# A change to a kernel

A Trainium2 kernel in raw Bass. Each change is traced through the code before it is run; then its result is given, and at the end why.

## The inputs

From the reference program:

~~~python
D_MODEL = 1024
BATCH = 1
SEQ = 512
DEPTH = 1
N_HEADS = 8
N_KV_HEADS = 2
HEAD_DIM = 64
Q_PER_KV = N_HEADS // N_KV_HEADS
ROT_DIM = HEAD_DIM // 4
ROPE_THETA = 500000.0
CMP_LEN = 32
CMP_STRIDE = 16
CMP_HIDDEN = 256
SLC_LEN = 64
SLC_TOPK = 16
WINDOW = 512
Q_BLOCK = 128
ATTN_WIDTH = N_HEADS * HEAD_DIM
KV_WIDTH = N_KV_HEADS * HEAD_DIM
SSM_WIDTH = 512
SSM_GROUP = 16
SSM_GROUPS = SSM_WIDTH // SSM_GROUP
SSM_STATE = 64
SSM_CHUNK = 128
D_FF = 2816
CONV_WIDTH = 3
EPS = 1e-6
NEG_INF = -1e30
FORCE_SCORE = 1e4
IN_SIZES = (ATTN_WIDTH, KV_WIDTH, KV_WIDTH, KV_WIDTH, KV_WIDTH, KV_WIDTH, KV_WIDTH,
            3 * N_HEADS, SSM_WIDTH, D_MODEL, D_MODEL)
IN_OFFSETS = tuple(int(v) for v in np.cumsum(IN_SIZES)[:-1])
D_IN = int(sum(IN_SIZES))
kernel_name = "hybrid_nsa_s5_convffn_block"
~~~

The reference program's inputs, by name, type and shape:

~~~text
x: float32 [1, 512, 1024]
positions: int32 [1, 512]
norm_mix: float32 [1, 1024]
w_in: float32 [1, 1024, 3864]
cmp_k_pe: float32 [1, 32, 64]
cmp_k_w1: float32 [1, 2048, 256]
cmp_k_w2: float32 [1, 256, 64]
cmp_v_pe: float32 [1, 32, 64]
cmp_v_w1: float32 [1, 2048, 256]
cmp_v_w2: float32 [1, 256, 64]
ssm_a_re: float32 [1, 32, 64]
ssm_a_im: float32 [1, 32, 64]
ssm_b_re: float32 [1, 32, 64, 16]
ssm_b_im: float32 [1, 32, 64, 16]
ssm_c_re: float32 [1, 32, 16, 64]
ssm_c_im: float32 [1, 32, 16, 64]
ssm_d: float32 [1, 512]
ssm_log_dt: float32 [1, 32]
ssm_w_glu: float32 [1, 512, 512]
w_proj_a: float32 [1, 512, 1024]
w_proj_b: float32 [1, 512, 1024]
w_out: float32 [1, 1024, 1024]
norm_ffn: float32 [1, 1024]
w_up: float32 [1, 1024, 5632]
conv_w: float32 [1, 3, 5632]
conv_b: float32 [1, 5632]
w_down: float32 [1, 2816, 1024]
norm_final: float32 [1024]
~~~

## The kernel

This version passes the check below. Parts that the changes do not touch are left out, as marked.

~~~python
from contextlib import ExitStack
import math
import numpy as np
import concourse.bass as bass
from concourse import mybir
from concourse.alu_op_type import AluOpType as ALU
ACT = mybir.ActivationFunctionType
F32 = mybir.dt.float32
F32R = mybir.dt.float32r
BF16 = mybir.dt.bfloat16
I32 = mybir.dt.int32
AX = mybir.AxisListType.X
P = 128
T = 512
D = 1024
KT = D // P
NQT = T // P
HD = 64
NKV = 2
REP = 4
NCMP = 31
NCP = 32
DFF = 2816
UPC = DFF // P
NSSM = 512
G = 32
GH = 16
NST = 64
TC = 8
NC = T // TC
NP = G // 2
HP = NP // 2
EPS = 1e-6
NEG = -1e30
RING = 4
TWO_PI = 2 * math.pi
# ... lines 37 to 39 left out
MAGIC = 1.5 * 2 ** 23
LN2H = float(np.float32(355.0 / 512.0))
LN2L = float(np.float32(math.log(2) - 355.0 / 512.0))
U_V = 0
U_KC, U_VC = 3, 4
U_U = 5
U_W1K = (9, 11, 13, 15)
U_W1V = (17, 19, 20, 22)
U_KSL, U_KWN = 10, 12
U_Q = (14, 16, 18, 21)
U_G = 23
U_GLU = 39
U_M = 41
U_O = 49
U_UP = 57
U_DN = 101
NU = 125
VN = 256 + 24
CST = {}
PRE = {}
LATE = {}
def _columns(table, names):
    at = 0
    for name, n in names:
        table[name] = (at, at + n)
        at += n
    return at
N_CST = _columns(CST, [("ident", P), ("perm", P), ("causal", P), ("cadd", NQT * 64), ("c01", NQT * 64),
                       ("freq", 1), ("eye16", GH)])
N_PRE = _columns(PRE, [("ldt", NP), ("are", NP), ("aim", NP), ("bre", NP * GH), ("bim", NP * GH),
                       ("cre", NP * GH), ("cim", NP * GH), ("w2k", 2 * HD), ("w2v", 2 * HD),
                       ("pek", 16), ("pev", 16), ("d", G)])
N_LATE = _columns(LATE, [("gmix", KT), ("gffn", KT), ("gfin", KT), ("cw", 2 * UPC * 3), ("cb", 2 * UPC)])
class Count:
    def __init__(self, eng, sem, start=0):
        self.eng, self.sem, self.n, self.reg, self.per, self.at = eng, sem, start, None, 0, 0
    def inc(self, ins):
        ins.then_inc(self.sem, 1)
        self.n += 1
        return ins
    def wait(self, back=0):
        value = self.n - back
        self.eng.wait_ge(self.sem, value if self.reg is None else self.reg * self.per + value)
    def step(self, ins):
        self.inc(ins)
        self.wait()
    def enter(self, reg, per):
        self.reg, self.per, self.at = reg, per, self.n
    def leave(self, times):
        assert self.n - self.at == self.per, (self.n - self.at, self.per)
        self.n = self.at + self.per * times
        self.reg = None
def build(nc, wst, xT, cst_d, pre_d, late_d, pos_d, outT):
    with ExitStack() as ctx:
        def at(name, shape, dt, offset):
            return nc.alloc_sbuf_tensor_at(name, shape, dt, offset=offset)
        def sem(name):
            return ctx.enter_context(nc.semaphore(name))
        K = 1024
# ... lines 99 to 108 left out
        epsc = at("epsc", [P, 1], F32, B0 + 101 * K + 512)
        R0 = B0 + 102 * K
        q32 = at("q32", [P, REP, T], F32, R0)
        ksh = at("ksh", [P, 2, NKV, T], F32R, R0 + 8 * K)
        ksl = at("ksl", [P, 2, NKV, T], F32R, R0 + 16 * K)
        vst = at("vst", [P, NQT, 2 * NKV, P], F32R, R0 + 24 * K)
        kch = at("kch", [P, NKV, NCP], F32R, R0 + 32 * K)
        kcl = at("kcl", [P, NKV, NCP], F32R, R0 + 32 * K + 256)
        vcs = at("vcs", [2 * NCP, NKV, P], F32R, R0 + 32 * K + 512)
        gt = at("gt", [P, NQT, 24], F32, R0 + 33 * K + 512)
        identb = at("identb", [P, P], BF16, R0 + 34 * K)
        maskb = at("maskb", [P, P], BF16, R0 + 34 * K + 256)
        R1 = R0 + 34 * K + 512
        pre = at("pre", [P, N_PRE], F32, R1)
        cosT = at("cosT", [P, T], F32, R1 + 6 * K)
        sinT = at("sinT", [P, T], F32, R1 + 8 * K)
        xr = at("xr", [P, 2, T], F32, R1 + 10 * K)
        rt = at("rt", [P, 2, T], F32, R1 + 14 * K)
        x2 = at("x2", [P, NKV, T], F32, R1 + 18 * K)
        fl32 = at("fl32", [P, 16, NKV, NCMP], F32, R1 + 26 * K)
        flh = at("flh", [P, 16, NKV, NCMP], F32R, R1 + 30 * K)
        fll = at("fll", [P, 16, NKV, NCMP], F32R, R1 + 34 * K)
        kcs = at("kcs", [P, NCMP], F32, R0 + 33 * K + 896)
        g32 = at("g32", [P, 2, NKV, NCMP], F32, R1 + 38 * K)
        sm = at("sm", [P, 32, NP], F32, R1 + 38 * K + 512)
        pw = at("pw", [P, 2, TC + 1, NP], F32, R1 + 40 * K + 512)
        bbar = at("bbar", [P, 2, NP, GH], F32, R1 + 24 * K)
        bb = at("bb", [P, 2, 2, NP, GH], F32, R1 + 42 * K - 256)
        ltab = at("ltab", [P, 2, HP, TC + 1, GH], F32, R1 + 46 * K - 256)
        ttab = at("ttab", [P, 2, HP, P], F32, R1 + 55 * K - 256)
        vre = at("vre", [P, 2, HP, NC], F32, R1 + 63 * K - 256)
        uin = at("uin", [P, 2 * HP, NC], F32, R1 + 67 * K + 256)
        rtab = at("rtab", [P, 2, HP, NC], F32, R1 + 18 * K)
        w2t = at("w2t", [P, 2, HP, P], F32, B0)
        ksb = at("ksb", [GH, 2 * HP, P], F32, B0)
        mtab = at("mtab", [P, 2 * HP, P], F32, B0 + 8 * K)
        atmp = at("atmp", [P, HP * (TC + 1) * GH], F32, R1 + 63 * K - 256)
        xs = at("xs", [P, 2, 2, HP, NC], F32, R1 + 55 * K - 256)
        ysb = at("ysb", [P, 2 * HP, NC], F32, R1 + 26 * K)
        uperm = at("uperm", [P, 2, TC, NC], F32, R1 + 10 * K)
        posi = at("posi", [P, T], I32, R1 + 22 * K)
        bank = [ctx.enter_context(nc.psum_tensor(f"bank{i}", [P, 512], F32)) for i in range(8)]
        u_scr = nc.dram_tensor("u_scr", (NSSM, TC, NC), F32, kind="Internal").ap()
        y_scr = nc.dram_tensor("y_scr", (NSSM, TC, NC), F32, kind="Internal").ap()
        def psum(i, *dims):
            v = bank[i][:]
            if not dims:
                return v
            n = int(np.prod(dims))
            names = "abcd"[:len(dims)]
            return v[:, 0:n].rearrange(f"p ({' '.join(names)}) -> p {' '.join(names)}",
                                       **dict(zip(names, dims)))
        def c(name, rows=slice(None)):
            return cst[rows, CST[name][0]:CST[name][1]]
        def pr(name, rows=slice(None)):
            return pre[rows, PRE[name][0]:PRE[name][1]]
        def lt(name):
            return late[:, LATE[name][0]:LATE[name][1]]
# ... lines 167 to 171 left out
        sq_ok, ss_ok = sem("sq_ok"), sem("ss_ok")
        var_ok, sd_ok = sem("var_ok"), sem("sd_ok")
        ones_ok, zero_ok = sem("ones_ok"), sem("zero_ok")
        h_ok, hh_ok, hl_ok = sem("h_ok"), sem("hh_ok"), sem("hl_ok")
        dve, act, pool = sem("dve"), sem("act"), sem("pool")
        ang_ok, trig_ok = sem("ang_ok"), sem("trig_ok")
        rope_ok = sem("rope_ok")
        bf_ok = sem("bf_ok")
        v_hi, v_lo = sem("v_hi"), sem("v_lo")
        out_ok = sem("out_ok")
        fl_ok, flh_ok, fll_ok = sem("fl_ok"), sem("flh_ok"), sem("fll_ok")
        gelu_ok = sem("gelu_ok")
        vc_ok = sem("vc_ok")
        cmp_ok, cmpe_ok = sem("cmp_ok"), sem("cmpe_ok")
        perm_ok, roped = sem("perm_ok"), sem("roped")
        kh_ok, kl_ok = sem("kh_ok"), sem("kl_ok")
        u_put = [sem(f"u_put{i}") for i in range(4)]
        u_get = sem("u_get")
        w2_ok, tr_ok, t_ok = sem("w2_ok"), sem("tr_ok"), sem("t_ok")
        l_ok, kk_ok, kse_ok, kd_ok = sem("l_ok"), sem("kk_ok"), sem("kse_ok"), sem("kd_ok")
        m_in = sem("m_in")
        vm_ok, ve_ok, xs_ok = sem("vm_ok"), sem("ve_ok"), sem("xs_ok")
        ym_ok, ye_ok, y_put, y_in = sem("ym_ok"), sem("ye_ok"), sem("y_put"), sem("y_in")
        FEAT = [U_KC, U_VC] + [U_U + i for i in range(4)]
        FEAT += [U_KSL, U_KWN] + list(U_Q)
        place = {u: n for n, u in enumerate(FEAT)}
        rope_place = {u: n for n, u in enumerate([U_KSL, U_KWN] + list(U_Q))}
        ROPE_CMP = 4
        P_AT = (0, 128, 384, 768)
        S_AT = ((2, 384), (3, 0), (2, 0), (1, 0))
        PT_AT = ((4, 0), (5, 0), (6, 0), (5, 384))
        PS_AT = (0, 512, 1024, 896)
        BANKS = ((3,), (2, 0), (1,))
        yah = at("yah", [P, REP, T], F32R, R1)
        yal = at("yal", [P, REP, T], F32R, R1 + 8 * K)
        qs = at("qs", [P, NKV, T], F32R, R1 + 16 * K)
        prob = at("prob", [P, 1280], F32, R1 + 20 * K)
# ... lines 209 to 216 left out
        pctl = at("pctl", [2 * NCP, T], F32R, B0 + 12 * K)
        nmx, sums, scale = small[:, 0:4], small[:, 4:8], small[:, 8:12]
        cmx, csum = small[:, 16:24], small[:, 24:32]
        signal = at("signal", [P, 8], F32, B0 + 101 * K + 576)
# ... lines 221 to 265 left out
        def tail_sync(sp):
            for o in range(KT):
                sp.wait_ge(fin_ok, o + 1)
                sp.dma_start(outT[:, o, :], x32[:, o]).then_inc(out_put, 16)
            sp.wait_ge(out_put, 16 * KT)
        def tail_pe(pe, ready, three):
            M = nc.tensor
# ... lines 273 to 279 left out
            with pe.Fori(0, REP, 1) as r:
                def gates_part(j, part):
                    s = (U_G + j) % RING
                    if part == 0:
                        pe.wait_ge(w_lo, r * 4 + (U_G + j + 1))
                        pe.wait_ge(g_ok, r * 4 + (j + 1))
                    for k in range(4 * part, 4 * part + 4):
                        ins = three(psum(0), wh[:, s, k], wl[:, s, k], hh[:, k], hl[:, k], k == 0, k == KT - 1)
                    if part:
                        ins.then_inc(w_used, 1)
# ... lines 290 to 325 left out
                def values_product(i):
# ... lines 327 to 336 left out
                    if b:
                        pe.wait_ge(pch_ok, r * 2 + 2)
                        pe.wait_ge(pcl_ok, r * 2 + 2)
                        M.matmul(psum(7), vcs[:, kv], pcth[:], start=False, stop=False)
                        M.matmul(psum(7), vcs[:, kv], pctl[:], start=False, stop=True).then_inc(o_ok, 1)
                gates_part(0, 0)
                scores(0)
# ... lines 344 to 400 left out
            pe.wait_ge(acc_ok, 1)
            M.matmul(psum(7), ones[:], acc[:], start=True, stop=True).then_inc(ss2_ok, 1)
            pe.wait_ge(glus_ok, 4)
            with pe.Fori(0, UPC // 2, 1) as b:
# ... lines 405 to 426 left out
            pe.wait_ge(acc_ok, 2)
            M.matmul(psum(7), ones[:], acc3[:], start=True, stop=True).then_inc(ss2_ok, 1)
        def tail_act(a, prep, c_hi):
            A = nc.scalar
# ... lines 431 to 433 left out
            def prep_next(base, j, reg, per):
                u = base + j + RING
                a.wait_ge(w_in[u % RING], reg * (16 * per // RING) + 16 * (u // RING + 1))
                a.wait_ge(w_used, reg * per + (u - RING + 1))
                A.activation(wh[:, u % RING], wf[:, u % RING], ACT.Copy).then_inc(w_hi, 1)
            with a.Fori(0, REP, 1) as r:
                def exps(i):
                    for n, tiles in enumerate(BANKS):
                        a.wait_ge(mx_ok, r * 12 + (3 * i + n + 1))
                        for t in tiles:
                            bk, at_ = S_AT[t]
                            w_ = P * (t + 1)
                            A.activation(prob[:, P_AT[t]:P_AT[t] + w_], psum(bk)[:, at_:at_ + w_], ACT.Exp,
                                         bias=nmx[:, t:t + 1], scale=1.0, accum_out=sums[:, t:t + 1]).then_inc(e_ok, 1)
                def his(i):
                    for n in range(3):
                        a.wait_ge(pt_ok, r * 12 + (3 * i + n + 1))
                        if i == 1 and n == 2:
                            for half in range(2):
                                A.activation(pcth[:, 256 * half:256 * half + 256],
                                             psum(6)[64 * half:64 * half + 64, 256:512], ACT.Copy).then_inc(pch_ok, 1)
                        w_ = 256 if n == 2 else 512
                        A.activation(pth[:, 512 * n:512 * n + w_], psum(4 + n)[:, 0:w_], ACT.Copy).then_inc(pth_ok, 1)
                def gate_raw(j):
                    prep_next(U_G, j, r, 4)
                    A.activation(graw[:, bass.ds(r * 4 + j, 1), :].rearrange("p a b -> p (a b)"), psum(0),
                                 ACT.Copy).then_inc(g_ok, 1)
                def out_lo(kv):
                    a.wait_ge(o_ok, r * 2 + (kv + 1))
                    a.wait_ge(o_free, r * 2 + (kv + 1))
                    A.activation(olo[0:HD], psum(7)[HD:P], ACT.Copy).then_inc(ol_ok, 1)
                for kv in range(NKV):
                    rows = slice(64 * kv, 64 * kv + 64)
# ... lines 467 to 488 left out
            for i in range(4):
                A.activation(yg[:, i].rearrange("p (c j) -> p j c", j=TC), yraw[:, i],
                             ACT.Gelu_apprx_tanh).then_inc(ygelu, 1)
                a.wait_ge(ygelu, i + 1)
                A.activation(ygh[:, i], yg[:, i], ACT.Copy).then_inc(ygh_ok, 1)
            def gate_sigmoids(blocks):
                for n in blocks:
                    A.activation(graw[:, n:n + KT + 1:KT, :], graw[:, n:n + KT + 1:KT, :],
                                 ACT.Sigmoid).then_inc(sg_ok, 1)
# ... lines 498 to 500 left out
            for n in range(4):
# ... lines 502 to 510 left out
                a.wait_ge(yb_ok, n + 1)
                A.activation(ybh[:, n], yb[:, n % 2], ACT.Copy).then_inc(ybh_ok, 1)
            gate_sigmoids(range(3, KT))
            with a.Fori(0, (U_UP - U_M) // RING, 1) as b:
# ... lines 515 to 518 left out
            with a.Fori(0, UPC // 2, 1) as b:
                for p_ in range(2):
# ... lines 521 to 525 left out
                    A.activation(gth[:, bass.ds(b * 2 + p_, 1), :].rearrange("p a b -> p (a b)"), sl[:],
                                 ACT.Copy).then_inc(gh_ok, 1)
            with a.Fori(0, (NU - U_DN - RING) // RING, 1) as b:
                for j in range(RING):
# ... lines 530 to 532 left out
        def tail_dve(v, own, tt, ts, stt):
            V = nc.vector
            v.wait_ge(ym_ok, 2)
            v.wait_ge(ye_ok, 4)
            def flat2(ap):
                return ap.rearrange("p a b -> p (a b)")
# ... lines 539 to 542 left out
            with v.Fori(0, REP, 1) as r:
                own.enter(r, 52)
                def maxima(i):
                    for n, tiles in enumerate(BANKS):
# ... lines 547 to 549 left out
                        for t in tiles:
                            bk, at_ = S_AT[t]
                            w_ = P * (t + 1)
                            own.inc(V.tensor_reduce(small[:, 36 + t:37 + t], psum(bk)[:, at_:at_ + w_], AX, ALU.max))
                        own.wait()
                        for m, t in enumerate(tiles):
                            ins = V.tensor_scalar(nmx[:, t:t + 1], small[:, 36 + t:37 + t], -1.0, None, ALU.mult)
# ... lines 557 to 573 left out
                def los(i):
                    for n in range(3):
                        v.wait_ge(pth_ok, r * 12 + (3 * i + n + 1))
                        cols = slice(512 * n, 512 * n + (256 if n == 2 else 512))
                        V.tensor_tensor(ptl[:, cols], psum(4 + n)[:, 0:cols.stop - cols.start],
                                        pth[:, cols].bitcast(F32), ALU.subtract).then_inc(ptl_ok, 1)
                    if i == 1:
                        v.wait_ge(pch_ok, r * 2 + 2)
                        for half in range(2):
                            cols = slice(256 * half, 256 * half + 256)
                            V.tensor_tensor(pctl[:, cols], psum(6)[64 * half:64 * half + 64, 256:512],
                                            pcth[:, cols].bitcast(F32), ALU.subtract).then_inc(pcl_ok, 1)
                def head_out(kv):
                    v.wait_ge(ol_ok, r * 2 + (kv + 1))
                    V.tensor_tensor(y32[64 * kv:64 * kv + 64], psum(7)[0:HD], olo[0:HD], ALU.add).then_inc(o_free, 1)
                def flat4(x_):
                    return x_[:].rearrange("p a b c -> p (a b c)")
# ... lines 591 to 598 left out
                own.step(V.tensor_reduce(cmx, pc8, AX, ALU.max))
                V.tensor_tensor(pc8, pc8, cmx.unsqueeze(2).to_broadcast([P, 8, NCP]), ALU.subtract).then_inc(cm_ok, 1)
                scaled(0)
                v.wait_ge(ec_ok, r + 1)
# ... lines 603 to 607 left out
                tt(c4, c4, gt[:, :, bass.ds(r * 2, 2)], ALU.mult)
                V.tensor_tensor(pc8, pc8, csum.unsqueeze(2).to_broadcast([P, 8, NCP]), ALU.mult).then_inc(pc_ok, 1)
                los(0)
                maxima(1)
# ... lines 612 to 635 left out
            with v.Fori(0, 2, 1) as b:
                own.enter(b, 12)
                for j in range(4):
# ... lines 639 to 641 left out
                    for i in range(2):
                        own.inc(V.tensor_tensor(mt[:, j % 2, i], psum(4 + 2 * (j % 2) + i),
                                                flat2(graw[:, bass.ds(b * 4 + (8 * i + j), 1), :]), ALU.mult))
                    own.wait()
                    V.tensor_tensor(mt[:, j % 2, 0], mt[:, j % 2, 0], mt[:, j % 2, 1], ALU.add).then_inc(mg_ok, 1)
                    v.wait_ge(mg_ok, b * 4 + (j + 3))
# ... lines 648 to 669 left out
            def inverse_rms(n, tmp):
                v.wait_ge(ss2_ok, n)
                V.tensor_scalar(tmp[:, 0], psum(7), 1.0 / D, EPS, ALU.mult, ALU.add).then_inc(var2_ok, 1)
                v.wait_ge(sd2_ok, n)
                own.step(V.reciprocal(rs[:], tmp[:, 1]))
                tt(tmp[:, 2], rs[:], rs[:], ALU.mult)
                tt(tmp[:, 2], tmp[:, 2], tmp[:, 0], ALU.mult)
                ts(tmp[:, 2], tmp[:, 2], -0.5, ALU.mult, 1.5, ALU.add)
                tt(rs[:], rs[:], tmp[:, 2], ALU.mult)
# ... lines 679 to 727 left out
            def load(u, s, back):
                if back is not None:
                    sp.wait_ge(w_lo, back)
                sp.dma_start(wf[:, s], wst[u]).then_inc(w_in[s], 16)
# ... lines 732 to 746 left out
            def split(s, hi, used):
                g.wait_ge(w_hi, hi)
                if used is not None:
                    g.wait_ge(w_used, used)
                nc.gpsimd.tensor_tensor(wl[:, s], wf[:, s], wh[:, s].bitcast(F32),
                                        ALU.subtract).then_inc(w_lo, 1)
# ... lines 753 to 762 left out
        def _(a):
# ... lines 764 to 769 left out
            def prep(u):
                a.wait_ge(w_in[u % RING], 16 * (u // RING + 1))
                if u >= RING:
                    a.wait_ge(w_used, u - RING + 1)
                c_hi.inc(nc.scalar.activation(wh[:, u % RING], wf[:, u % RING], ACT.Copy))
# ... lines 775 to 782 left out
            a.wait_ge(var_ok, 1)
            nc.scalar.activation(rt[:, 1], rt[:, 0], ACT.Sqrt).then_inc(sd_ok, 1)
            for k in range(KT):
                a.wait_ge(h_ok, k + 1)
                nc.scalar.activation(hh[:, k], x32[:, k], ACT.Copy).then_inc(hh_ok, 1)
            a.wait_ge(ang_ok, 1)
            for n in range(2):
                nc.scalar.activation(rt[:, n], rt[:, n], ACT.Sin).then_inc(trig_ok, 1)
            def values():
                a.wait_ge(w_used, 3)
                for t in range(NQT):
                    nc.scalar.activation(vst[:, t, :, 0:HD], psum(2 + t)[:, 0:256].rearrange("p (c d) -> p c d", d=HD),
                                         ACT.Copy)
                    nc.scalar.activation(gt[:, t, :], psum(2 + t)[:, 256:VN], ACT.Sigmoid).then_inc(v_hi, 1)
            def stack(n):
                if n:
                    a.wait_ge(fl_ok, 1)
                for kv in range(NKV):
                    src = psum(n % 2)[64 * kv:64 * kv + 64, :]
                    nc.scalar.activation(x2[0:64, kv, :], src, ACT.Copy)
                    ins = nc.scalar.activation(x2[64:128, kv, 0:T - 1], src[:, 1:T], ACT.Copy)
                c_out.inc(ins)
            def feature_done(u):
                a.wait_ge(w_used, u + 1)
            def u_block(i):
                n = place[U_U + i]
                if i >= 2:
                    a.wait_ge(u_put[i - 2], 16)
                c_out.step(nc.scalar.activation(uperm[:, i % 2], psum(n % 2)[:].rearrange("p (c j) -> p j c", j=TC),
                                                ACT.Copy))
                a.dma_start(u_scr[P * i:P * i + P], uperm[:, i % 2]).then_inc(u_put[i], 16)
            def rope_block(u):
                m = rope_place[u]
                if m < 2:
                    a.wait_ge(u_put[2 + m], 16)
                else:
                    a.wait_ge(roped, m - 1)
                c_out.inc(nc.scalar.activation(xr[:, m % 2], psum(place[u] % 2), ACT.Copy))
            def flat_hi(n):
                a.wait_ge(fl_ok, n + 1)
                if n:
                    a.wait_ge(w_used, U_W1K[3] + 1)
                nc.scalar.activation(flh[:], fl32[:], ACT.Copy).then_inc(flh_ok, 1)
            def keys(b):
                a.wait_ge(roped, b + 1)
                for kv in range(NKV):
                    for half in range(2):
                        ins = nc.scalar.activation(ksh[64 * half:64 * half + 64, b, kv, :],
                                                   rt[64 * kv:64 * kv + 64, 1, :], ACT.Copy)
                        ins.then_inc(kh_ok, 1)
            def u_load(hf):
                for i in range(2 * hf, 2 * hf + 2):
                    a.wait_ge(u_put[i], 16)
                if hf:
                    a.wait_ge(ym_ok, 1)
                for m in range(TC):
                    a.dma_start(uin[GH * m:GH * m + GH],
                                u_scr.rearrange("(g h) j c -> h j g c", h=GH)[:, TC - 1 - m, 16 * hf:16 * hf + 16, :]
                                ).then_inc(u_get, 16)
            def turned(n):
                a.wait_ge(tr_ok, n + 1)
                if n == 2:
                    a.wait_ge(ym_ok, 1)
                for i in range(2):
                    nc.scalar.activation(ttab[:, n % 2, 4 * i:4 * i + 4, :].rearrange("p a b -> p (a b)"),
                                         psum(3 + i), ACT.Copy).then_inc(t_ok, 1)
            def toeplitz(hf):
                a.wait_ge(kse_ok, hf + 1)
                if hf:
                    a.wait_ge(ym_ok, 1)
                else:
                    a.wait_ge(zero_ok, 4)
                for m in range(TC):
                    j = TC - 1 - m
                    a.dma_start(mtab[GH * m:GH * m + GH, :, GH * j:P],
                                ksb[:, :, 0:GH * (TC - j)]).then_inc(m_in, 16)
            def sums(hf):
                a.wait_ge(vm_ok, hf + 1)
                a.wait_ge(l_ok, hf + 1)
                for i in range(2):
                    nc.scalar.activation(vre[:, i].rearrange("p a b -> p (a b)"), psum(3 + i),
                                         ACT.Copy).then_inc(ve_ok, 1)
            def y_store(hf):
                a.wait_ge(ym_ok, hf + 1)
                if hf:
                    a.wait_ge(y_put, 16 * TC)
                else:
                    a.wait_ge(fll_ok, 2)
                for i in range(2):
                    ins = nc.scalar.activation(ysb[:, 8 * i:8 * i + 8, :].rearrange("p a b -> p (a b)"),
                                               psum(3 + i), ACT.Copy)
                    ins.then_inc(ye_ok, 1)
                a.wait_ge(ye_ok, 2 * hf + 2)
                for j in range(TC):
                    a.dma_start(y_scr.rearrange("(g h) j c -> h j g c", h=GH)[:, j, 16 * hf:16 * hf + 16, :],
                                ysb[GH * j:GH * j + GH]).then_inc(y_put, 16)
            def gelu(n):
                a.wait_ge(w_used, (U_W1V if n else U_W1K)[3] + 1)
                if n:
                    a.wait_ge(cmp_ok, 1)
                for i in range(2):
                    nc.scalar.activation(g32[:, i].rearrange("p a b -> p (a b)"), psum(6 + i)[:, 0:62],
                                         ACT.Gelu_apprx_tanh).then_inc(gelu_ok, 1)
            def kcmp_out():
                a.wait_ge(cmp_ok, 1)
                nc.scalar.activation(kcs[:], psum(5)[:, 0:NCMP], ACT.Copy).then_inc(cmpe_ok, 1)
            def kcmp_hi():
                a.wait_ge(roped, ROPE_CMP + 1)
                a.wait_ge(zero_ok, 3)
                for kv in range(NKV):
                    for half in range(2):
                        nc.scalar.activation(kch[64 * half:64 * half + 64, kv, 0:NCMP],
                                             rt[64 * kv:64 * kv + 64, 1, 0:NCMP], ACT.Copy).then_inc(kh_ok, 1)
            def vcmp_hi():
                a.wait_ge(cmp_ok, 2)
                a.wait_ge(zero_ok, 3)
                for kv in range(NKV):
                    nc.scalar.activation(vcs[NCP * kv:NCP * kv + NCMP, kv, 0:HD],
                                         psum(5)[NCP * kv:NCP * kv + NCMP, 0:HD], ACT.Copy).then_inc(cmpe_ok, 1)
            after = {
                2: [values],
                3: [lambda: stack(0), lambda: flat_hi(0)],
                4: [lambda: stack(1)],
                5: [lambda: u_block(0)], 6: [lambda: u_block(1)], 7: [lambda: u_block(2), lambda: u_load(0)],
                8: [lambda: u_block(3)],
                10: [lambda: rope_block(U_KSL)],
                12: [lambda: rope_block(U_KWN), lambda: turned(0), lambda: keys(0)],
                14: [lambda: rope_block(U_Q[0]), lambda: turned(1), lambda: keys(1)],
                15: [lambda: gelu(0), lambda: flat_hi(1)],
                16: [lambda: rope_block(U_Q[1])],
                17: [lambda: sums(0), kcmp_out],
                18: [lambda: rope_block(U_Q[2]), lambda: toeplitz(0)],
                20: [kcmp_hi, lambda: y_store(0), lambda: u_load(1), lambda: turned(2)],
                21: [lambda: rope_block(U_Q[3]), lambda: turned(3)],
                22: [lambda: gelu(1)],
            }
            for v in range(U_G):
                if v in after:
                    feature_done(v)
                    for f in after[v]:
                        f()
                prep(v + RING)
            sums(1)
            vcmp_hi()
            toeplitz(1)
            y_store(1)
            tail_act(a, prep, c_hi)
        @block.vector
        def _(v):
            own = Count(v, dve)
            V = nc.vector
            def tt(o, x, y, op):
                own.step(V.tensor_tensor(o, x, y, op))
            def ts(o, x, s1, op1, s2=None, op2=None):
                if op2 is None:
                    own.step(V.tensor_scalar(o, x, s1, None, op1))
                else:
                    own.step(V.tensor_scalar(o, x, s1, s2, op1, op2))
            def stt(o, x, s1, op1, y, op2):
                own.step(V.scalar_tensor_tensor(out=o, in0=x, scalar=s1, in1=y, op0=op1, op1=op2))
            names = ["dt", "ar", "th", "k", "r", "e", "t0", "t1", "s", "co", "c1", "sn", "cs", "gr", "gi", "fr", "fi",
                     "den", "rho"] + [f"u{2 ** i}{x}" for i in range(6) for x in "ri"]
            S = {n: sm[:, i, :] for i, n in enumerate(names)}
            assert len(names) <= 32
            def horner(o, x, coefs):
                ts(o, x, coefs[0], ALU.mult)
                for c_ in coefs[1:]:
                    stt(o, o, c_, ALU.add, x, ALU.mult)
            v.wait_ge(pre_in, 16)
            f = [1.0 / math.factorial(i) for i in range(12)]
            exp_c = [f[8], f[7], f[6], f[5], f[4], f[3], f[2], f[1]]
            ts(S["t0"], pr("ldt"), -150.0, ALU.max, 130.0, ALU.min)
            ts(S["k"], S["t0"], 1.0 / math.log(2), ALU.mult, MAGIC, ALU.add)
            ts(S["k"], S["k"], MAGIC, ALU.subtract)
# ... lines 957 to 983 left out
            def h_lo(k):
                v.wait_ge(hh_ok, k + 1)
                c_hl.inc(V.tensor_tensor(hl[:, k], x32[:, k], hh[:, k].bitcast(F32), ALU.subtract))
# ... lines 987 to 991 left out
            h_lo(KT - 1)
            c_hl.wait()
            v.wait_ge(pos_in, 16)
            v.wait_ge(cst_in, 16)
# ... lines 996 to 1003 left out
            tt(rt[:, 1], rt[:, 1], rt[:, 0], ALU.max)
            V.tensor_scalar(rt[:, 1], rt[:, 1], -1.0, math.pi / 2, ALU.mult, ALU.add).then_inc(ang_ok, 1)
            v.wait_ge(trig_ok, 2)
            stt(sinT[:], rt[:, 0], 2.0, ALU.mult, rt[:, 1], ALU.mult)
# ... lines 1008 to 1015 left out
            def flat(n):
                v.wait_ge(out_ok, n + 1)
                if n:
                    v.wait_ge(fll_ok, 1)
                pe = pr("pev" if n else "pek").unsqueeze(2).to_broadcast([P, 16, NCMP])
                for kv in range(NKV):
                    span = x2[:, kv, :]
                    src = bass.AP(tensor=span.tensor, offset=span.offset, ap=[list(span.ap[0]), [2, 16], [16, NCMP]])
                    (c_fl if kv else own).step(V.tensor_tensor(fl32[:, :, kv, :], src, pe, ALU.add))
            def flat_lo(n):
                v.wait_ge(flh_ok, n + 1)
                V.tensor_tensor(fll[:], fl32[:], flh[:].bitcast(F32), ALU.subtract).then_inc(fll_ok, 1)
# ... lines 1028 to 1063 left out
            def square(zr, zi, xr_, xi):
                tt(S["t0"], xr_, xr_, ALU.mult)
                tt(S["t1"], xi, xi, ALU.mult)
                stt(zi, xr_, 2.0, ALU.mult, xi, ALU.mult)
                tt(zr, S["t0"], S["t1"], ALU.subtract)
# ... lines 1069 to 1078 left out
            def power(lo, hi, by):
                n = hi - lo + 1
                xr_, xi = pw[:, 0, lo:hi + 1, :], pw[:, 1, lo:hi + 1, :]
                br, bi = (pw[:, i, by, :].unsqueeze(1).to_broadcast([P, n, NP]) for i in range(2))
                zr, zi = pw[:, 0, lo + by:hi + by + 1, :], pw[:, 1, lo + by:hi + by + 1, :]
                tt(prod[:, 0:n], xi, bi, ALU.mult)
                tt(zr, xr_, br, ALU.mult)
                tt(zr, zr, prod[:, 0:n], ALU.subtract)
                tt(prod[:, 0:n], xi, br, ALU.mult)
                tt(zi, xr_, bi, ALU.mult)
                tt(zi, zi, prod[:, 0:n], ALU.add)
# ... lines 1090 to 1102 left out
            for e in range(2):
                rows = slice(64 * e, 64 * e + 64)
                own.step(V.tensor_copy(bb[rows, :, e], bbar[rows]))
            def cplx(dst_r, dst_i, pr_, pi_, qr, qi, tmp, negate=False, last=own):
                tt(dst_r, pr_, qr, ALU.mult)
                tt(tmp, pi_, qi, ALU.mult)
                tt(dst_r, dst_r, tmp, ALU.subtract)
                tt(dst_i, pr_, qi, ALU.mult)
                tt(tmp, pi_, qr, ALU.mult)
                if negate:
                    last.step(V.scalar_tensor_tensor(out=dst_i, in0=dst_i, scalar=-1.0, in1=tmp, op0=ALU.mult,
                                                     op1=ALU.subtract))
                else:
                    last.step(V.tensor_tensor(dst_i, dst_i, tmp, ALU.add))
            def input_table(hf):
                pairs = slice(HP * hf, HP * hf + HP)
                if hf:
                    v.wait_ge(m_in, 16 * TC)
                tmp = atmp[:, 0:HP * TC * GH].rearrange("p (a b c) -> p a b c", a=HP, b=TC)
                w = [w2t[:, i].rearrange("p a (b c) -> p a b c", b=TC) for i in range(2)]
                pq = [pw[:, i, 0:TC, pairs].rearrange("p k a -> p a k").unsqueeze(3).to_broadcast([P, HP, TC, GH])
                      for i in range(2)]
                q = [bbar[:, i, pairs, :].unsqueeze(2).to_broadcast([P, HP, TC, GH]) for i in range(2)]
                cplx(w[0], w[1], pq[0], pq[1], q[0], q[1], tmp, last=c_w2)
            def output_table(hf):
                pairs = slice(HP * hf, HP * hf + HP)
                if hf:
                    v.wait_ge(ym_ok, 1)
                tmp = atmp[:, 0:HP * (TC + 1) * GH].rearrange("p (a b c) -> p a b c", a=HP, b=TC + 1)
                pq = [pw[:, i, :, pairs].rearrange("p k a -> p a k").unsqueeze(3).to_broadcast([P, HP, TC + 1, GH])
                      for i in range(2)]
                q = [pr(n).rearrange("p (a b) -> p a b", b=GH)[:, pairs, :].unsqueeze(2).to_broadcast(
                    [P, HP, TC + 1, GH]) for n in ("cre", "cim")]
                cplx(ltab[:, 0], ltab[:, 1], pq[0], pq[1], q[0], q[1], tmp, negate=True, last=c_l)
            def phases(hf):
                pairs = slice(HP * hf, HP * hf + HP)
                own.step(V.memset(rtab[:, 0, :, 0:1], 1.0))
                own.step(V.memset(rtab[:, 1, :, 0:1], 0.0))
                for i in range(6):
                    m = 2 ** i
                    u_ = [S[f"u{m}{x}"][:, pairs].unsqueeze(2).to_broadcast([P, HP, m]) for x in "ri"]
                    lo, hi = slice(0, m), slice(m, 2 * m)
                    cplx(rtab[:, 0, :, hi], rtab[:, 1, :, hi], rtab[:, 0, :, lo], rtab[:, 1, :, lo], u_[0], u_[1],
                         rt[:, 0].rearrange("p (a b) -> p a b", a=HP)[:, :, lo])
            def lags(hf):
                v.wait_ge(kk_ok, hf + 1)
                for q in range(4):
                    own.inc(V.tensor_copy(ksb[:, 4 * q:4 * q + 4, :].rearrange("p a b -> p (a b)"),
                                           psum(5)[32 * q:32 * q + GH, :]))
                own.wait()
                skip = rt[0:GH, 0, 0:256].rearrange("p (a b) -> p a b", b=GH)
                tt(skip, c("eye16", slice(0, GH)).unsqueeze(1).to_broadcast([GH, 16, GH]),
                   pr("d", slice(0, GH))[:, 16 * hf:16 * hf + 16].unsqueeze(2).to_broadcast([GH, 16, GH]), ALU.mult)
                V.tensor_tensor(ksb[:, :, 0:GH], ksb[:, :, 0:GH], skip, ALU.add).then_inc(kse_ok, 1)
                v.wait_ge(kse_ok, hf + 1)
            def states(hf):
                v.wait_ge(ve_ok, 2 * hf + 2)
                R, I = rtab[:, 0], rtab[:, 1]
                z = [xs[:, 0, 0], xs[:, 1, 0]]
                t3 = rt[:, 0].rearrange("p (a b) -> p a b", a=HP)
                tt(z[0], R, vre[:, 0], ALU.mult)
                tt(t3, I, vre[:, 1], ALU.mult)
                tt(z[0], z[0], t3, ALU.add)
                tt(z[1], R, vre[:, 1], ALU.mult)
                tt(t3, I, vre[:, 0], ALU.mult)
                tt(z[1], z[1], t3, ALU.subtract)
                ts(t3, S["rho"][:, HP * hf:HP * hf + HP].unsqueeze(2).to_broadcast([P, HP, NC]), 1.0, ALU.mult)
                own.step(V.memset(t3[:, :, 0:1], 0.0))
                for i in range(2):
                    own.step(V.tensor_tensor_scan(vre[:, i].rearrange("p a b -> p (a b)"), rt[:, 0],
                                                  z[i].rearrange("p a b -> p (a b)"), 0.0, ALU.mult, ALU.add))
                own.step(V.memset(xs[:], 0.0))
                for e in range(2):
                    rows = slice(64 * e, 64 * e + 64)
                    cplx(xs[rows, 0, e, :, 1:NC], xs[rows, 1, e, :, 1:NC], vre[rows, 0, :, 0:NC - 1],
                         vre[rows, 1, :, 0:NC - 1], R[rows, :, 0:NC - 1], I[rows, :, 0:NC - 1],
                         t3[rows, :, 0:NC - 1], last=c_xs if e else own)
            def rope(n, dst):
                v.wait_ge(perm_ok, n + 1)
                w = NCMP if n == ROPE_CMP else T
                src = kcs[:] if n == ROPE_CMP else xr[:, (n - (n > ROPE_CMP)) % 2]
                at_ = slice(31, None, 16) if n == ROPE_CMP else slice(None)
                tt(rt[:, 0, 0:w], src, cosT[:, at_], ALU.mult)
                tt(dst, psum(2)[:, 0:w], sinT[:, at_], ALU.mult)
                c_roped.step(V.tensor_tensor(dst, dst, rt[:, 0, 0:w], ALU.add))
            def keys_lo(b):
                v.wait_ge(kh_ok, 4 * b + 4)
                for kv in range(NKV):
                    rows, other = slice(64 * kv, 64 * kv + 64), slice(64 - 64 * kv, 128 - 64 * kv)
                    own.step(V.tensor_tensor(ksl[rows, b, kv, :], rt[rows, 1, :], ksh[rows, b, kv, :].bitcast(F32),
                                             ALU.subtract))
                    own.inc(V.tensor_copy(ksl[other, b, kv, :], ksl[rows, b, kv, :].bitcast(F32)))
                own.wait()
            def compressed_keys_lo():
                v.wait_ge(kh_ok, 12)
                for kv in range(NKV):
                    rows, other = slice(64 * kv, 64 * kv + 64), slice(64 - 64 * kv, 128 - 64 * kv)
                    own.step(V.tensor_tensor(kcl[rows, kv, 0:NCMP], rt[rows, 1, 0:NCMP],
                                             kch[rows, kv, 0:NCMP].bitcast(F32), ALU.subtract))
                    own.step(V.tensor_copy(kcl[other, kv, 0:NCMP], kcl[rows, kv, 0:NCMP].bitcast(F32)))
            def compressed_values_lo():
                v.wait_ge(cmpe_ok, 3)
                for kv in range(NKV):
                    rows = slice(NCP * kv, NCP * kv + NCMP)
                    V.tensor_tensor(vcs[rows, kv, HD:P], psum(5)[rows, 0:HD], vcs[rows, kv, 0:HD].bitcast(F32),
                                    ALU.subtract).then_inc(vc_ok, 1)
            input_table(0)
            rope(0, rt[:, 1])
            keys_lo(0)
            output_table(0)
            rope(1, rt[:, 1])
            keys_lo(1)
            phases(0)
            rope(2, q32[:, 0])
            lags(0)
            flat_lo(1)
            rope(3, q32[:, 1])
            states(0)
            rope(4, rt[:, 1, 0:NCMP])
            compressed_keys_lo()
            input_table(1)
            phases(1)
            rope(5, q32[:, 2])
            output_table(1)
            rope(6, q32[:, 3])
            compressed_values_lo()
            lags(1)
            states(1)
            tail_dve(v, own, tt, ts, stt)
        @block.tensor
        def _(pe):
            M = nc.tensor
            def ready(u):
                pe.wait_ge(w_lo, u + 1)
            def three(out, s_hi, s_lo, m_hi, m_lo, first, last):
                M.matmul(out, s_hi, m_hi, start=first, stop=False)
                M.matmul(out, s_hi, m_lo, start=False, stop=False)
                return M.matmul(out, s_lo, m_hi, start=False, stop=last)
            pe.wait_ge(ones_ok, 2)
            for k in range(KT):
                pe.wait_ge(sq_ok, k + 1)
                M.matmul(psum(7), ones[:], xr[:, k % 2], start=(k == 0), stop=(k == KT - 1)).then_inc(ss_ok, 1)
            for m in range(3):
                ready(U_V + m)
                for kk in range(3 if m < 2 else 2):
# ... lines 1248 to 1251 left out
                    for t in range(NQT):
                        tok = slice(P * t, P * t + P)
                        ins = three(psum(2 + t)[:, 0:VN], hh[:, k, tok], hl[:, k, tok], w_[0], w_[1],
                                    k == 0, k == KT - 1)
                ins.then_inc(w_used, 1)
            def feature(u):
                n = place[u]
                ready(u)
                if n >= 2:
                    pe.wait_ge(out_ok, n - 1)
                for k in range(KT):
                    ins = three(psum(n % 2), wh[:, u % RING, k], wl[:, u % RING, k], hh[:, k], hl[:, k],
                                k == 0, k == KT - 1)
                ins.then_inc(w_used, 1)
            def compress(u, n, m):
                ready(u)
                if m == 0:
                    pe.wait_ge(fll_ok, n + 1)
                    if n:
                        pe.wait_ge(gelu_ok, 2)
                for i in range(4):
                    for hc in range(2):
                        w_ = [b_[:, u % RING].rearrange("p a b -> p (a b)")[:, 256 * i + P * hc:256 * i + P * hc + P]
                              for b_ in (wh, wl)]
                        x_ = [b_[:, 4 * m + i].rearrange("p a b -> p (a b)") for b_ in (flh, fll)]
                        ins = three(psum(6 + hc)[:, 0:62], w_[0], w_[1], x_[0], x_[1], m == 0 and i == 0,
                                    m == 3 and i == 3)
                ins.then_inc(w_used, 1)
            def compress_out(n):
                pe.wait_ge(gelu_ok, 2 * n + 2)
                if n:
                    pe.wait_ge(cmpe_ok, 1)
                else:
                    pe.wait_ge(kse_ok, 1)
                w2 = pr("w2v" if n else "w2k").rearrange("p (a b) -> p a b", b=HD)
                for kv in range(NKV):
                    for hc in range(2):
                        if n:
                            ins = M.matmul(psum(5)[NCP * kv:NCP * kv + NCMP, 0:HD], g32[:, hc, kv, :], w2[:, hc, :],
                                           start=(hc == 0), stop=(hc == 1))
                        else:
                            ins = M.matmul(psum(5)[64 * kv:64 * kv + 64, 0:NCMP], w2[:, hc, :], g32[:, hc, kv, :],
                                           start=(hc == 0), stop=(hc == 1))
                ins.then_inc(cmp_ok, 1)
            def partner(n):
                src = kcs[:] if n == ROPE_CMP else xr[:, (n - (n > ROPE_CMP)) % 2]
                w = NCMP if n == ROPE_CMP else T
                if n == ROPE_CMP:
                    pe.wait_ge(cmpe_ok, 1)
                else:
                    pe.wait_ge(out_ok, 6 + n - (n > ROPE_CMP) + 1)
                if n:
                    pe.wait_ge(roped, n)
                else:
                    pe.wait_ge(v_lo, NQT)
                    pe.wait_ge(cst_in, 16)
                M.matmul(psum(2)[:, 0:w], c("perm"), src, start=True, stop=True).then_inc(perm_ok, 1)
            def turn(n):
                if n == 0:
                    pe.wait_ge(v_lo, NQT)
                    pe.wait_ge(cst_in, 16)
                pe.wait_ge(w2_ok, n // 2 + 1)
                if n % 2:
                    pe.wait_ge(t_ok, 2 * n)
                elif n:
                    pe.wait_ge(ye_ok, 2)
                for i in range(HP):
                    ins = M.transpose(psum(3 + i // 4)[:, P * (i % 4):P * (i % 4) + P], w2t[:, n % 2, i], c("ident"))
                ins.then_inc(tr_ok, 1)
            def lag_blocks(hf):
                pe.wait_ge(l_ok, hf + 1)
                if hf:
                    pe.wait_ge(vc_ok, 2)
                for gl in range(2 * HP):
                    q, col = gl // 4, P * (gl % 4)
                    for i in range(2):
                        ins = M.matmul(psum(5)[32 * q:32 * q + GH, col:col + P],
                                       bb[:, i, gl % 2, HP * hf + gl // 2, :],
                                       ltab[:, i, gl // 2, 0:TC, :].rearrange("p a b -> p (a b)"),
                                       start=(i == 0), stop=(i == 1))
                ins.then_inc(kk_ok, 1)
            def chunk_sums(hf):
                pe.wait_ge(t_ok, 4 * hf + 4)
                pe.wait_ge(u_get, 16 * TC * (hf + 1))
                for i in range(2):
                    for gl in range(2 * HP):
                        e, hp = gl % 2, gl // 2
                        ins = M.matmul(psum(3 + i)[64 * e:64 * e + 64, NC * hp:NC * hp + NC],
                                       ttab[:, i, hp, 64 * e:64 * e + 64], uin[:, gl, :], start=True, stop=True)
                ins.then_inc(vm_ok, 1)
            def ssm_out(hf):
                pe.wait_ge(m_in, 16 * TC * (hf + 1))
                pe.wait_ge(xs_ok, hf + 1)
                pe.wait_ge(ve_ok, 2 * hf + 2)
                for gl in range(2 * HP):
                    e, hp = gl % 2, gl // 2
                    out = psum(3 + gl // 8)[:, NC * (gl % 8):NC * (gl % 8) + NC]
                    M.matmul(out, mtab[:, gl, :], uin[:, gl, :], start=True, stop=False)
                    for i in range(2):
                        ins = M.matmul(out, ltab[:, i, hp, 1:TC + 1, :].rearrange("p a b -> p (a b)"),
                                       xs[:, i, e, hp, :], start=False, stop=(i == 1))
                ins.then_inc(ym_ok, 1)
            for u in [U_KC, U_VC] + [U_U + i for i in range(4)]:
# ... lines 1355 to 1362 left out
            partner(1)
            feature(U_Q[0])
            turn(1)
            compress(U_W1K[3], 0, 3)
            lag_blocks(0)
            feature(U_Q[1])
            partner(2)
            chunk_sums(0)
            compress(U_W1V[0], 1, 0)
            compress_out(0)
            feature(U_Q[2])
            partner(3)
            compress(U_W1V[1], 1, 1)
# ... lines 1376 to 1379 left out
            turn(2)
            feature(U_Q[3])
            turn(3)
            compress(U_W1V[3], 1, 3)
# ... lines 1384 to 1389 left out
def _blocks(w):
    return w.reshape(-1, P, w.shape[1]).transpose(1, 0, 2)
def _pack(i):
# ... lines 1393 to 1397 left out
    def put(u, a, at=0):
        a = np.asarray(a).reshape(P, -1)
        wst[u][:, at:at + a.shape[1]] = a
# ... lines 1401 to 1434 left out
    def cput(name, a):
        a = np.asarray(a, np.float32).reshape(np.shape(a)[0], -1)
        cst[:a.shape[0], CST[name][0]:CST[name][1]] = a
# ... lines 1438 to 1453 left out
    cput("freq", np.tile(row, 2)[:, None])
    cput("eye16", np.eye(GH))
    pre = np.zeros((P, N_PRE), np.float32)
    def pput(name, a):
        a = np.asarray(a).reshape(np.shape(a)[0], -1)
        pre[:a.shape[0], PRE[name][0]:PRE[name][1]] = a
    def pairs(a):
        return a.reshape(NP, 2 * NST, *a.shape[2:]).swapaxes(0, 1)
# ... lines 1462 to 1474 left out
    def lput(name, a):
        late[:, LATE[name][0]:LATE[name][1]] = np.asarray(a).reshape(P, -1)
# ... lines 1477 to 1485 left out
_DT = {"pos": I32}
_ORDER = ("wst", "xT", "cst", "pre", "late", "pos")
def _program(nc, arrays):
    args = [nc.dram_tensor(f"in_{n}", arrays[n].shape, _DT.get(n, F32), kind="ExternalInput").ap() for n in _ORDER]
    out = nc.dram_tensor("out", (P, KT, T), F32, kind="ExternalOutput").ap()
    build(nc, *args, out)
def kernel(**inputs):
    import concourse.bacc as _bacc
    from concourse.bass_utils import run_bass_kernel_spmd as _run
    arrays = _pack(inputs)
    nc = _bacc.Bacc("TRN2", target_bir_lowering=False, num_devices=1)
    _program(nc, arrays)
    r = _run(nc, [{f"in_{n}": a for n, a in arrays.items()}], core_ids=[0])
    outT = np.asarray(r.results[0]["out"])
    return np.ascontiguousarray(outT.transpose(2, 1, 0).reshape(1, T, D))
~~~

## The check

Each version is built for the chip and then run in the instruction-level simulator with its race detector on. The run must end, and the outputs must be finite and agree with the reference within bounds. A version can fail by a data race, a semaphore race, a deadlock, NaN or inf, wrong values, a read of memory that it has not written, or a refusal by the build. The simulator fills memory that was never written with NaN and refuses most reads of bytes that still belong to an earlier tile.

## Change 1, to the kernel above

~~~diff
--- before.py
+++ after.py
@@ -124,6 +124,7 @@
         sinT = at("sinT", [P, T], F32, R1 + 8 * K)
         xr = at("xr", [P, 2, T], F32, R1 + 10 * K)
         rt = at("rt", [P, 2, T], F32, R1 + 14 * K)
+        skip = at("skip", [P, G, GH], F32, R1 + 22 * K)
         x2 = at("x2", [P, NKV, T], F32, R1 + 18 * K)
         fl32 = at("fl32", [P, 16, NKV, NCMP], F32, R1 + 26 * K)
         flh = at("flh", [P, 16, NKV, NCMP], F32R, R1 + 30 * K)
@@ -187,6 +188,7 @@
         kh_ok, kl_ok = sem("kh_ok"), sem("kl_ok")
         u_put = [sem(f"u_put{i}") for i in range(4)]
         u_get = sem("u_get")
+        sk_ok = sem("sk_ok")
         w2_ok, tr_ok, t_ok = sem("w2_ok"), sem("tr_ok"), sem("t_ok")
         l_ok, kk_ok, kse_ok, kd_ok = sem("l_ok"), sem("kk_ok"), sem("kse_ok"), sem("kd_ok")
         m_in = sem("m_in")
@@ -847,7 +849,11 @@
                     nc.scalar.activation(ttab[:, n % 2, 4 * i:4 * i + 4, :].rearrange("p a b -> p (a b)"),
                                          psum(3 + i), ACT.Copy).then_inc(t_ok, 1)
             def toeplitz(hf):
-                a.wait_ge(kse_ok, hf + 1)
+                a.wait_ge(kk_ok, hf + 1)
+                for q in range(4):
+                    nc.scalar.activation(ksb[:, 4 * q:4 * q + 4, :].rearrange("p a b -> p (a b)"),
+                                         psum(5)[32 * q:32 * q + GH, :], ACT.Copy).then_inc(kse_ok, 1)
+                a.wait_ge(kse_ok, 4 * hf + 4)
                 if hf:
                     a.wait_ge(ym_ok, 1)
                 else:
@@ -910,8 +916,8 @@
                 14: [lambda: rope_block(U_Q[0]), lambda: turned(1), lambda: keys(1)],
                 15: [lambda: gelu(0), lambda: flat_hi(1)],
                 16: [lambda: rope_block(U_Q[1])],
-                17: [lambda: sums(0), kcmp_out],
-                18: [lambda: rope_block(U_Q[2]), lambda: toeplitz(0)],
+                17: [lambda: sums(0), lambda: toeplitz(0), kcmp_out],
+                18: [lambda: rope_block(U_Q[2])],
                 20: [kcmp_hi, lambda: y_store(0), lambda: u_load(1), lambda: turned(2)],
                 21: [lambda: rope_block(U_Q[3]), lambda: turned(3)],
                 22: [lambda: gelu(1)],
@@ -1144,17 +1150,11 @@
                     lo, hi = slice(0, m), slice(m, 2 * m)
                     cplx(rtab[:, 0, :, hi], rtab[:, 1, :, hi], rtab[:, 0, :, lo], rtab[:, 1, :, lo], u_[0], u_[1],
                          rt[:, 0].rearrange("p (a b) -> p a b", a=HP)[:, :, lo])
-            def lags(hf):
-                v.wait_ge(kk_ok, hf + 1)
-                for q in range(4):
-                    own.inc(V.tensor_copy(ksb[:, 4 * q:4 * q + 4, :].rearrange("p a b -> p (a b)"),
-                                           psum(5)[32 * q:32 * q + GH, :]))
-                own.wait()
-                skip = rt[0:GH, 0, 0:256].rearrange("p (a b) -> p a b", b=GH)
-                tt(skip, c("eye16", slice(0, GH)).unsqueeze(1).to_broadcast([GH, 16, GH]),
-                   pr("d", slice(0, GH))[:, 16 * hf:16 * hf + 16].unsqueeze(2).to_broadcast([GH, 16, GH]), ALU.mult)
-                V.tensor_tensor(ksb[:, :, 0:GH], ksb[:, :, 0:GH], skip, ALU.add).then_inc(kse_ok, 1)
-                v.wait_ge(kse_ok, hf + 1)
+            def skips():
+                own.step(V.memset(skip[:], 0.0))
+                V.tensor_tensor(skip[0:GH], c("eye16", slice(0, GH)).unsqueeze(1).to_broadcast([GH, G, GH]),
+                                pr("d", slice(0, GH)).unsqueeze(2).to_broadcast([GH, G, GH]),
+                                ALU.mult).then_inc(sk_ok, 1)
             def states(hf):
                 v.wait_ge(ve_ok, 2 * hf + 2)
                 R, I = rtab[:, 0], rtab[:, 1]
@@ -1209,13 +1209,13 @@
             input_table(0)
             rope(0, rt[:, 1])
             keys_lo(0)
+            skips()
             output_table(0)
             rope(1, rt[:, 1])
             keys_lo(1)
             phases(0)
+            flat_lo(1)
             rope(2, q32[:, 0])
-            lags(0)
-            flat_lo(1)
             rope(3, q32[:, 1])
             states(0)
             rope(4, rt[:, 1, 0:NCMP])
@@ -1226,7 +1226,6 @@
             output_table(1)
             rope(6, q32[:, 3])
             compressed_values_lo()
-            lags(1)
             states(1)
             tail_dve(v, own, tt, ts, stt)
         @block.tensor
@@ -1282,7 +1281,7 @@
                 if n:
                     pe.wait_ge(cmpe_ok, 1)
                 else:
-                    pe.wait_ge(kse_ok, 1)
+                    pe.wait_ge(kse_ok, 4)
                 w2 = pr("w2v" if n else "w2k").rearrange("p (a b) -> p a b", b=HD)
                 for kv in range(NKV):
                     for hc in range(2):
@@ -1320,6 +1319,7 @@
                 ins.then_inc(tr_ok, 1)
             def lag_blocks(hf):
                 pe.wait_ge(l_ok, hf + 1)
+                pe.wait_ge(sk_ok, 1)
                 if hf:
                     pe.wait_ge(vc_ok, 2)
                 for gl in range(2 * HP):
@@ -1328,7 +1328,9 @@
                         ins = M.matmul(psum(5)[32 * q:32 * q + GH, col:col + P],
                                        bb[:, i, gl % 2, HP * hf + gl // 2, :],
                                        ltab[:, i, gl // 2, 0:TC, :].rearrange("p a b -> p (a b)"),
-                                       start=(i == 0), stop=(i == 1))
+                                       start=(i == 0), stop=False)
+                    ins = M.matmul(psum(5)[32 * q:32 * q + GH, col:col + GH], c("eye16"),
+                                   skip[:, 2 * HP * hf + gl, :], start=False, stop=True)
                 ins.then_inc(kk_ok, 1)
             def chunk_sums(hf):
                 pe.wait_ge(t_ok, 4 * hf + 4)
~~~

### Trace

1. The diff, hunk by hunk.
 - Buffer `skip`, `[P, G, GH]` F32, at R1+22K.
 - Semaphore `sk_ok`.
 - `toeplitz`: ACT now waits `kk_ok`, copies bank 5 to `ksb` in four pieces (`kse_ok` +4 per half), then waits 4·hf+4.
 - ACT schedule: `toeplitz(0)` moves from slot 18 to slot 17, between `sums(0)` and `kcmp_out`.
 - `lags` is removed and `skips()` added on DVE.
 - DVE order: `skips()` after `keys_lo(0)`, `flat_lo(1)` before `rope(2)`, both `lags` calls gone.
 - `compress_out(0)` waits `kse_ok` 4.
 - `lag_blocks` waits `sk_ok` 1 and adds a third matmul per group, `c("eye16")` × `skip`, into 16 columns of bank 5.

2. Bytes of `skip`: 32·16·4 = 2048, so R1+22K to R1+24K. `x2` and `rtab` are 4 KiB at R1+18K and end at 22K; `bbar` begins at 24K. The printed overlaps are `posi` (22K to 24K) and, in the tail, `prob` (5 KiB from R1+20K). DVE waits `pos_in`, and by the time of `skips()` it has passed `v.wait_ge(trig_ok, 2)`, which follows the angle work. The `posi` read itself is in omitted lines. `prob` is written by ACT's `exps` after `y_store(1)`, which waits `ym_ok` 2. `ssm_out(1)` needs `m_in` 256, whose second half follows `kk_ok` 2, so both halves' reads of `skip` are over. This overlap is ordered.

3. Who writes all 128 rows of `skip`? `own.step(V.memset(skip[:], 0.0))` writes them and waits; then rows 0 to 15 receive `eye16`·`d` and `sk_ok` rises. PE waits `sk_ok` 1 before its first read. The increment sits on the second DVE instruction, issued after a wait on the first, so it covers both. Both inputs start at partition 0, so there is no quadrant mismatch. DVE waited `cst_in` and `pre_in` earlier; PE waited `cst_in` in `partner(0)` or `turn(0)`.

4. Is the value right? Output is `eye16.T @ skip`, contraction over 128 rows, M = 16, N = 16. Rows 16 to 127 of `skip` are zero, and `cput` fills `eye16` only in its first 16 rows; the creation of `cst` is in omitted lines. The result is `skip[m, n]` = d[m, g] on the diagonal. Group index `2 * HP * hf + gl` is 0 for the first, 7 in the middle, 15 at the end of half 0, and 16 to 31 in half 1. The old code used `pr("d")[:, 16*hf:16*hf+16]` and columns `0:GH` of each group, which is `col:col + GH` here. The terms agree. Operands are both F32, like `perm` with `xr`.

5. Do the PSUM bits serve the third matmul? For gl = 0, q = 0, col = 0: the first has `start=True`, clears bank 5 in quadrant 0, and sets columns 0 to 127. The second adds. The third, `start=False`, finds bits set in columns 0 to 15 and adds. gl = 1 then clears the same quadrant's bits, but group 0 is complete and its data stays. gl = 15 uses quadrant 3, column 384, in the same way. Columns 16 to 127 are now not addressed by the group's `stop=True` matmul. The Trainium skill says in its PSUM page that `last_mm` has no observable effect on hardware, so this closes on the numbers there.

6. `kk_ok` sits on the last added matmul. The TensorE page says matmuls complete in program order, so at `kk_ok` 1 all of bank 5 is in place. ACT reads it with four copies `[16, 512]` from partitions 32q into partitions 0 to 15 of `ksb`; ScalarE may read PSUM, and the F32 SBUF output is legal. PE's next bank-5 write is `compress_out(0)`, after `kse_ok` 4, when all four reads have finished. No bank conflict arises in half 0.

7. `ksb` shares B0 to B0+8K with `w2t`. Can ACT overwrite `w2t` before the transposes read it? `turn(0)` and `turn(1)` precede `lag_blocks(0)` on PE, so `kk_ok` 1 covers them. `input_table(1)` rewrites `w2t` after `m_in` 128, which means the eight DMAs from `ksb` landed. For half 1, `m_in` leads to `w2_ok`, `turn(2)` and on to `kk_ok` 2, provided the omitted tail of PE keeps `lag_blocks(1)` after `turn(3)`. DMA start is guarded by `a.wait_ge(kse_ok, 4 * hf + 4)`, 4 then 8, with ACT the sole printed incrementer.

8. Does slot 17 deadlock? ACT enters with `w_used` 18, from `compress(17)`. On PE before that are `lag_blocks(0)` and `chunk_sums(0)`, so `sums(0)` and `kk_ok` 1 are satisfied without ACT's new work. `toeplitz(0)` yields `kse_ok` 4, releasing `compress_out(0)`, which gives `cmp_ok` 1 to `kcmp_out`. Had `toeplitz(0)` remained at slot 18, `kcmp_out` would have blocked it; the move avoids that. `zero_ok` 4 is now needed one slot sooner, with `prep(20)` done rather than `prep(21)`; its producer is in omitted lines.

9. `compress(17)` also needs `fll_ok` 2. DVE's `flat_lo(1)` waits `flh_ok` 2 from ACT slot 15, where `gelu(0)` and `flat_hi(1)` need `w_used` 16. Slot 14 needs `roped` 2, given by `rope(1)`, earlier on DVE. Nothing there needs `rope(2)`, so moving `flat_lo(1)` ahead makes no cycle. `rope(2)` then waits `partner(2)`, which needs `roped` 2 and `out_ok` 9 from slot 14. `lag_blocks(0)` needs `l_ok` 1 and `sk_ok` 1, both issued before `rope(1)`.

10. Waits lost with `lags`: DVE's `kk_ok` and `kse_ok`. Later DVE writes include `fll` (guarded through `flh_ok`, since `flat_hi(1)` waits for the last `U_W1K` block), `w2t` (`m_in`), `ltab` (`ym_ok` 1, after `lag_blocks(0)` on PE), and `xs` (`ve_ok`). The old scratch in `rt[:, 0]` is no longer used. These remain guarded.

11. Half 1: ACT runs `sums(1)`, `vcmp_hi`, `toeplitz(1)`. `lag_blocks(1)` waits `vc_ok` 2; DVE's `compressed_values_lo` gets `cmpe_ok` 3 from `vcmp_hi`, which precedes the blocking `kk_ok` 2 wait. `states(1)` needs only `ve_ok` 4. ACT's reads of bank 5 finish before `m_in` 256, which `ssm_out(1)` needs before the tail. No cycle appears.

12. No fault was found. The riskiest new access is ACT's read of bank 5 into `ksb`, closed by `a.wait_ge(kk_ok, hf + 1)` ahead and `pe.wait_ge(kse_ok, 4)` behind. Remaining doubt lies in the omitted `zero_ok` producer and any hidden user of `kse_ok`. The forecast is a pass.

Verdict before the run: it passes the check (chance of passing: 83 in 100).

### Result

The version passed the check.

## Why change 1 passed

A near version deadlocked:

~~~text
DeadlockException: Deadlock detected!
simulate(): machine quiescent with 25 timeline(s) still parked — deadlock:
  Core 0: ACT waits for PE, PE waits for ACT.
  The program has branches, so an instruction said to be still to come may never run.
  Core 0: ACT is stuck at I-460 (Activation, kernel.py:894): cmp_ok (Sem140) is 0 and must be >= 1. PE I-3342 (Matmult, kernel.py:1292) would add 1, but comes 3 instructions after I-3339, where PE is stuck; 1 more instruction would add to it.
  Core 0: PE is stuck at I-3339 (Matmult, kernel.py:1292): kse_ok (Sem157) is 0 and must
~~~

From that version to this one:

~~~diff
--- before.py
+++ after.py
@@ -917,6 +917,6 @@
                 15: [lambda: gelu(0), lambda: flat_hi(1)],
                 16: [lambda: rope_block(U_Q[1])],
-                17: [lambda: sums(0), kcmp_out],
-                18: [lambda: rope_block(U_Q[2]), lambda: toeplitz(0)],
+                17: [lambda: sums(0), lambda: toeplitz(0), kcmp_out],
+                18: [lambda: rope_block(U_Q[2])],
                 20: [kcmp_hi, lambda: y_store(0), lambda: u_load(1), lambda: turned(2)],
                 21: [lambda: rope_block(U_Q[3]), lambda: turned(3)],
~~~

The version could most easily have broken in the order of ACT's work. Moving the copy of bank 5 into `ksb` from DVE to ACT makes ACT the producer of `kse_ok`, and PE's `compress_out(0)` now waits with `pe.wait_ge(kse_ok, 4)` before its first matmul. That call also produces `cmp_ok`, for which ACT's `kcmp_out` waits with `a.wait_ge(cmp_ok, 1)`. ACT must therefore copy before it waits.

The line that keeps this right is `17: [lambda: sums(0), lambda: toeplitz(0), kcmp_out]`. `toeplitz(0)` needs `kk_ok` 1, which PE's `lag_blocks(0)` gives before `compress_out(0)`. Its four copies bring `kse_ok` to 4, PE proceeds, and `cmp_ok` rises.

The near version kept `17: [lambda: sums(0), kcmp_out]` with `toeplitz(0)` in slot 18. Its message shows the cycle: ACT stuck at I-460 with `cmp_ok` 0, PE stuck at I-3339 with `kse_ok` 0, and the increment of `cmp_ok` in I-3342, three instructions later.

In the kernel before change 1, DVE's `lags(0)` raised `kse_ok`, so ACT could wait in `kcmp_out` first. The deciding rule comes from code and message: an engine's instruction stream must not wait on a result that depends on its own later instruction.

The trace in hindsight. The forecast was right. Step 8 decided it: it follows `kse_ok` to `cmp_ok` and states that leaving `toeplitz(0)` at slot 18 would have blocked behind `kcmp_out`, which is the near version's deadlock. Recounted: `skip` 2048 bytes, `kse_ok` 4 then 8, `m_in` 128 then 256, `out_ok` 9 for `partner(2)`.

Steps 2, 4, 7 and 8 leaned partly on left-out lines: the `posi` read, the creation of `cst`, PE's tail and the producer of `zero_ok`. The pass settles the doubts about `zero_ok` and a hidden user of `kse_ok` for the simulator; a chip was not run.

To carry over. When a copy moves to another engine, list that engine's own waits ahead of the copy and check that none depends, through another engine's instruction stream, on the semaphore the copy raises.
